# Normalised block with windowed attention, gated delta-rule branch and residual output

A Trainium2 kernel in Tile, and a series of changes to it. Each change is traced through the code, then its result is given.

The kernel first runs `deltanet`, where generators for loading, operands, `inverse`, chains and weights are advanced at most once per slot by `step_slot`, and `launch` starts new ones when state such as `live`, `invbusy` and `chains` allows. Weights and activations are split into fp16 high and low parts so that three matmuls give a product, and the results that later phases need are parked in DRAM tiles such as `hdr`, `zad` and `wod`. The attention phase then goes through four head pairs; each `slot` projects one 128-row tile, scores one queued unit, and finishes units queued earlier. Its last part merges the two branches and applies the output weights read back from `wod`. Semaphores and buffer slots come from the framework, and `Pinned`, when switched on, chains the instructions of an engine in the order in which they are written.

## The inputs

The reference program's inputs, by name, type and shape:

~~~text
x_prompt: float32 [1, 1024, 1024]
x_sample: float32 [1, 2048, 1024]
norm_g: float32 [1, 1024]
w_in: float32 [1, 1024, 6160]
attn_q_norm_g: float32 [1, 64]
attn_k_norm_g: float32 [1, 64]
attn_rpb: float32 [1, 8, 15, 31]
dn_conv_w: float32 [1, 5, 1536]
dn_a_log: float32 [1, 2, 4]
dn_dt_bias: float32 [1, 2, 4]
dn_norm_g: float32 [1, 128]
w_branch_a: float32 [1, 512, 1024]
w_branch_b: float32 [1, 512, 1024]
w_out: float32 [1, 1024, 1024]
~~~

## The kernel

This version passes the check below. Parts that the changes do not touch are left out, as marked.

~~~python
from contextlib import ExitStack
import numpy as np
import concourse.bass as bass
import concourse.tile as tile
from concourse import bass_isa, mybir
F32 = mybir.dt.float32
F16 = mybir.dt.float16
BF16 = mybir.dt.bfloat16
I32 = mybir.dt.int32
AF = mybir.ActivationFunctionType
ALU = mybir.AluOpType
AX = mybir.AxisListType
PSUM = bass.MemoryType.PSUM
DRAM = bass.MemoryType.DRAM
MUL, ADD, SUB, MAX, MIN = ALU.mult, ALU.add, ALU.subtract, ALU.max, ALU.min
D = 1024
EPS = 1e-6
NEG = -1e30
SEQS = (("s", 2048), ("p", 1024))
BLK = 512
NB = 6
QA, KA, VA, ZA, QB, KB, VB, ZB, BA, GA, GB = 0, 512, 1024, 1536, 2048, 2560, 3072, 3584, 4096, 4112, 5136
# ... lines 23 to 34 left out
def emit(nc, tc, x_prompt, x_sample, norm_g, w_in, attn_q_norm_g, attn_k_norm_g, attn_rpb, dn_conv_w, dn_a_log,
         dn_dt_bias, dn_norm_g, w_branch_a, w_branch_b, w_out, cst, y_prompt, y_sample):
    class Pinned:
        def __init__(self, eng, on=False):
            self.eng, self.on, self.last, self.cost = eng, on, None, 0.0
        def pin(self, on):
            self.on, self.last = on, None
        def __getattr__(self, name):
            f = getattr(self.eng, name)
            def call(*a, **k):
# ... lines 45 to 52 left out
                if self.on:
                    if self.last is not None:
                        tc.add_manual_dep(i.ins, self.last.ins.name,
# ... lines 56 to 60 left out
    V, S, G, T, SY = (Pinned(e) for e in (nc.vector, nc.scalar, nc.gpsimd, nc.tensor, nc.sync))
    win = w_in[0]
    def pool(name, bufs=1, side=None, space=None):
# ... lines 64 to 68 left out
        p = tc.tile_pool(name=name, bufs=bufs, **kw)
        return p, p.__enter__()
    def close(p):
        p.__exit__(None, None, None)
    p_dr, dr = pool("dr", space=DRAM)
    p_cp, cp = pool("cp")
    ident = cp.tile([128, 128], F32, name="ident")
    SY.dma_start(ident, cst[:, 0:128])
    pg = cp.tile([128, 1], F32, name="pg")
    def pow2(m, p, s, k, V=V):
        V.tensor_scalar_max(m, m, 1e-30)
        V.tensor_scalar(p.bitcast(I32), m.bitcast(I32), 0x7F800000, None, op0=ALU.bitwise_and)
        V.tensor_scalar(s.bitcast(I32), p.bitcast(I32), -1.0, float((254 + k) << 23), op0=MUL, op1=ADD)
    def rpow(out, in_, halves, n):
        G.tensor_tensor(out, in_, halves[:, 0:1].to_broadcast([128, n]), op=ALU.pow)
    mhalf = cp.tile([128, 1], F32, name="mhalf")
    G.memset(mhalf, -0.5)
    def allmax(sm, m2, m, ps):
        n = m.shape[1]
        for a in range(0, n, ps[2]):
            c = min(ps[2], n - a)
            pm = ps[0].tile([128, ps[2], 128], F32, name="pm", tag=ps[1])
            for i in range(c):
                T.transpose(pm[:, i], m[:, a + i:a + i + 1].to_broadcast([128, 128]), ident)
            V.tensor_reduce(m2[:, a:a + c], pm[:, 0:c], axis=AX.X, op=MAX)
    def amax(m, t):
        V.tensor_reduce(m, t.rearrange("p k c -> p (k c)"), axis=AX.X, op=MAX, apply_absolute_value=True)
    def whl(hi, lo, st, s):
        S.activation(hi, st, AF.Identity, scale=s)
        V.scalar_tensor_tensor(lo, in0=st, scalar=s, in1=hi, op0=MUL, op1=SUB)
    def gemm(ps, whi, wlo, hh, hl, kt=8, c0=0, c1=128, t0=0, t1=512):
        for k in range(kt):
            T.matmul(ps, whi[:, k, c0:c1], hh[:, k, t0:t1], start=(k == 0), stop=False)
            T.matmul(ps, whi[:, k, c0:c1], hl[:, k, t0:t1], start=False, stop=False)
            T.matmul(ps, wlo[:, k, c0:c1], hh[:, k, t0:t1], start=False, stop=(k == kt - 1))
    HB = BLK // 2
    hdr = [dr.tile([128, 2, 2, 8, HB], F16, name=f"hdr{b}") for b in range(NB)]
    obd = [dr.tile([512, BLK], F32, name=f"obd{b}") for b in range(NB)]
    zad = [dr.tile([512, BLK], F32, name=f"zad{b}") for b in range(NB)]
    szd = [dr.tile([512, BLK], F32, name=f"szd{b}") for b in range(NB)]
    gtd = [dr.tile([16, 128, HB], F32, name=f"gtd{i}") for i in range(2 * NB)]
# ... lines 110 to 112 left out
    def opn(*a, **k):
        q, t = pool(*a, **k)
        stk.append(q)
        return t
    abp = cp.tile([128, 8], F32, name="abp")
    pab, po_, sab, so_ = (abp[:, i:i + 1] for i in range(4))
    so4 = abp[:, 7:8]
    wt0 = dr.tile([128, 6 * 1024], F16, name="wt0")
    ud = dr.tile([48, 120, 32], F32, name="ud")
    wod = dr.tile([7, 128, 2, 4, 512], F16, name="wod")
    gg, pq, npq = (cp.tile([128, 1], F32, name=n) for n in ("gg", "pq", "npq"))
    zf = cp.tile([128, 8], F32, name="zf")
    def deltanet():
        SLOTS, UNITS, MOST, FIRST, LAST = 7, 33.5, 3000, (0, 4), (3, 5)
        sm = opn("sm", bufs=4)
        dcp = opn("dcp")
        wdp = opn("wdp", bufs=8)
        slot = opn("slot", bufs=SLOTS)
        wk = opn("wk", bufs=2)
        ps_tr = opn("ps_tr", bufs=2, space=PSUM)
        ps_sc = opn("ps_sc", bufs=3, space=PSUM)
        ps_lv = opn("ps_lv", bufs=1, space=PSUM)
        ps_mm = opn("ps_mm", bufs=2, space=PSUM)
        hp = opn("hp", bufs=2, side="right")
        TR = (ps_tr, "tr", 4)
        sn = 0
        later, mids, ends_ = {}, [], []
        gens = {c: [] for c in "SOIFHW"}
        def at(n, f, *a):
            later.setdefault(sn + n, []).append((f, a))
        def end(f, *a):
            ends_.append((f, a))
        def mid(f, *a):
            mids.append((f, a))
        def go(c, g):
            gens[c].append([sn, g])
        def advance(cs, most=None):
            for c in cs:
                for x in list(gens[c]):
                    if x[0] <= sn and (most is None or max(V.cost, S.cost) < most):
                        r = next(x[1], "end")
                        if r == "end":
                            gens[c].remove(x)
                        else:
                            x[0] = sn + (r or 1)
        def fill(u):
            while T.cost < u:
                if not next(filler, 0):
                    return
        def step_slot():
            nonlocal sn
            T.cost = V.cost = S.cost = 0.0
            for f, a in later.pop(sn, ()):
                f(*a)
            launch()
# ... lines 168 to 174 left out
            for f, a in mids:
                f(*a)
            mids.clear()
            for f, a in ends_:
                f(*a)
            ends_.clear()
            advance("F")
            fill(UNITS)
            sn += 1
        class Tile:
            def __init__(self, kind, i, c, h=0):
                self.kind, self.i, self.c, self.h, self.left, self.w, self.w_, self.half = kind, i, c, h, 12, None, None, 0
        GT = [(GA, GB)[i % 2] + 128 * (i // 2) for i in range(16)]
        gtile = iter([Tile("g", i, c) for i, c in enumerate(GT)])
        OFF = (0, 0, 0, 0, 3, 5, 7, 9)
        streams = [[Tile("r", i, c + 128 * h, h) for h in range(4)] for i, c in ((1, KB), (0, QB), (2, VB))]
        streams += [[Tile("z", i, c + 128 * h, h) for h in range(4)] for i, c in enumerate((ZB, ZA))]
        streams += [[next(gtile) for _ in range(4)] for _ in range(3)]
        for s in streams[:4]:
            s.append(next(gtile))
        tiles = [t for p in range(5) for s in streams for t in s[p:p + 1]]
        NT = len(tiles)
        for n, t in enumerate(tiles):
            t.n = n
        wsc, wfc = (dcp.tile([128, NT + 5], F32, name=n) for n in ("wsc", "wfc"))
        wm2 = dcp.tile([128, NT + 20, 2], F32, name="wm2")
        WD = 1
        c1 = dcp.tile([128, 8], F32, name="c1")
        gs, fba, dng, gm, dngz = c1[:, 0:1], c1[:, 1:2], c1[:, 2:3], c1[:, 3:4], c1[:, 4:8]
        grow = slot.tile([128, D], F32, name="grow", tag="KQ")
        mask = dcp.tile([128, 2, 128], BF16, name="mask")
        mask_ = slot.tile([128, 256], F32, name="mask_", tag="IT")
        ones = dcp.tile([128, 8], F32, name="ones")
        Q64 = dcp.tile([128, 4, 64], F32, name="Q64")
        G.memset(ones, 1.0)
        G.memset(wm2, 0.0)
        G.memset(Q64, 0.0)
        cw = dcp.tile([128, 60], F32, name="cw")
        nal = dcp.tile([128, 8], F32, name="nal")
        dtb = dcp.tile([128, 8], F32, name="dtb")
        def small():
            cwr = wk.tile([60, 128], F32, name="cwr", tag="gr", bufs=1)
# ... lines 217 to 223 left out
            cw_ps = ps_tr.tile([128, 512], F32, name="cw_ps", tag="tr")
# ... lines 225 to 229 left out
        def load_x(g):
            xt = slot.tile([128, D], F32, name="xt", tag="IT")
            SY.dma_start(xt, blk_src[g // 4][128 * (g % 4):128 * (g % 4) + 128, :])
            return xt
        def rms(xt):
            jk = slot.tile([128, D], BF16, name="jk", tag="Vt")
            ss = sm.tile([128, 2], F32, name="ss")
# ... lines 237 to 242 left out
        def normalise(xt, rs):
            V.scalar_tensor_tensor(xt, in0=xt, scalar=rs, in1=grow, op0=MUL, op1=MUL)
        def transposed(xt, hh, t0):
            pts = []
            for half in range(2):
                pt = ps_sc.tile([128, 4, 128], F32, name="pt", tag="sc")
# ... lines 249 to 254 left out
        def low_part(pts, hh, hl, t0):
            for half, pt in enumerate(pts):
                ks = slice(4 * half, 4 * half + 4)
                V.tensor_tensor(hl[:, ks, t0:t0 + 128], pt, hh[:, ks, t0:t0 + 128], op=SUB)
        def half_tiles():
            return tuple(hp.tile([128, 8, HB], F16, name=n) for n in ("hh", "hl"))
# ... lines 261 to 295 left out
        def cols(c, n=128):
            return win[:, c:c + n].rearrange("(k p) c -> p k c", p=128)
        def factors(a, b, ts):
            n = b - a
            m3 = sm.tile([128, 3, 8], F32, name="wma", bufs=2)
# ... lines 301 to 304 left out
            for c in range(0, n, 4):
                pm = ps_tr.tile([128, 4, 128], F32, name="pm", tag="tr")
# ... lines 307 to 323 left out
        def both(g):
            for _ in g:
                pass
        def two(t, st):
            w = wdp.tile([128, 2, 8, 128], F16, name="w")
# ... lines 329 to 333 left out
        def staged(src, k):
            n = src.shape[0] // 256
            st = wk.tile([128, n, src.shape[1]], F32, name="wst", tag="xt", bufs=2)
# ... lines 337 to 343 left out
        def split_tile(t, old, k):
# ... lines 345 to 348 left out
            if t.w_ is None:
                t.w_ = wdp.tile([128, 2, 8, 128], F16, name="w")
# ... lines 351 to 358 left out
        wba = [dcp.tile([128, 8, 16], F16, name=f"wba{i}") for i in range(2)]
        def load_first(t, tag):
            t.st = slot.tile([128, 8, 128], F32, name="wst", tag=tag)
            SY.dma_start(t.st, cols(t.c))
# ... lines 363 to 374 left out
        sb = wk.tile([128, 8, 16], F32, name="sb", tag="raw1")
# ... lines 376 to 382 left out
        def bias_table():
            gq2, gk2 = sm.tile([128, 1], F32, name="gq2", bufs=1), sm.tile([128, 1], F32, name="gk2", bufs=1)
            for j in range(2):
                SY.dma_start(gq2[64 * j:64 * j + 64], attn_q_norm_g[0].rearrange("(p o) -> p o", o=1))
                SY.dma_start(gk2[64 * j:64 * j + 64], attn_k_norm_g[0].rearrange("(p o) -> p o", o=1))
            rp = wk.tile([120, 64], F32, name="rp", tag="gr", bufs=1)
            rp, ng = rp[:, 0:31], rp[:, 32:64]
            SY.dma_start(rp, attn_rpb[0].rearrange("h r c -> (h r) c"))
            G.memset(ng, NEG)
            yield 2
            V.scalar_tensor_tensor(gg, in0=gq2, scalar=0.125, in1=gk2, op0=MUL, op1=MUL)
            V.scalar_tensor_tensor(gq2, in0=gg, scalar=-1.0, in1=gg, op0=MUL, op1=MAX)
            yield
            allmax(sm, gk2, gq2, TR)
            V.tensor_scalar_max(gk2, gk2, 2.0 ** -10)
            pow2(gk2, pq, gq2, 0)
            V.tensor_tensor(gg, gg, gq2, op=MUL)
            V.tensor_scalar_mul(npq, pq, -1.0)
            V.tensor_scalar_mul(rp, rp, gq2[:120])
            for ct in range(3):
                SY.dma_start(ud[16 * ct:16 * ct + 16].rearrange("i r k -> r i k"), ng[:, None, :].to_broadcast([120, 16, 32]))
            yield 3
            for ct, off in enumerate((0, -8, -16)):
                for ci in range(16):
                    w0 = (max(ci - 8, 0), ci, min(8 + ci, 16))[ct]
                    d0 = w0 + off - ci + 15
                    SY.dma_start(ud[16 * ct + ci, :, w0:w0 + 16], rp[:, d0:d0 + 16])
                    if ci % 2:
                        yield
        maxed, facs = [0, 0], [0]
        def weights(k):
            def max_(*a):
                yield from maximum(*a, k)
                maxed[k] += 1
# ... lines 417 to 448 left out
            m1 = sm.tile([128, 2], F32, name="am1", bufs=1)
            V.tensor_reduce(m1[:, 0:1], wm2[:, NT + 1:NT + 9], axis=AX.XY, op=MAX)
            V.tensor_reduce(m1[:, 1:2], wm2[:, NT + 9:NT + 17], axis=AX.XY, op=MAX)
            m3 = sm.tile([128, 3], F32, name="am4", bufs=1)
            V.tensor_reduce(m3, wm2[:, NT + 17:NT + 20], axis=AX.X, op=MAX)
            yield
            m2 = sm.tile([128, 2], F32, name="am2", bufs=1)
            allmax(sm, m2, m1, TR)
            pow2(m2, abp[:, 0:2], abp[:, 2:4], 14)
            V.tensor_scalar_mul(so4, so_, 0.25)
            outs.append(1)
            yield
            m2 = sm.tile([128, 3], F32, name="am3", bufs=1)
            allmax(sm, m2, m3, TR)
            s3 = sm.tile([128, 3], F32, name="as3", bufs=1)
            pow2(m2, abp[:, 4:7], s3, 14)
            for j, c in enumerate((QA, KA, VA)):
                while streams[4 + j][3].left:
                    yield
                wt = wdp.tile([128, 2, 8, 128], F16, name="w")
                sts = [staged(win[:, c:c + 128], i) for i in range(2)]
                yield 2
                for i, st in enumerate(sts):
                    whl(wt[:, 0, 4 * i:4 * i + 4], wt[:, 1, 4 * i:4 * i + 4], st, s3[:, j:j + 1])
                yield 2
                for a in range(2):
                    SY.dma_start(wt0[:, 1024 * (3 * a + j):1024 * (3 * a + j + 1)], wt[:, a].rearrange("p k c -> p (k c)"))
        outs = []
        def out_blocks(k):
            def low(out, x, hi):
                V.scalar_tensor_tensor(out, in0=x, scalar=so4, in1=hi, op0=MUL, op1=SUB)
            for i in range(k, 16, 2):
                p, q = divmod(i, 4)
                st = wk.tile([128, 4, 128], F32, name="wst", tag="raw1", bufs=2)
                for j, (a, b) in enumerate(((0, 1), (0, 0), (1, 0), (1, 1))):
                    r0, c0 = 256 * p + 128 * a, 512 * b + 128 * q
                    SY.dma_start(st[:, j], w_out[0][r0:r0 + 128, c0:c0 + 128])
                yield 1 + WD
                hi, lo = (wk.tile([128, 7, 128], F16, name="wos", tag=t, bufs=2) for t in ("raw0", "raw2"))
                S.activation(hi[:, 0:3], st[:, 1:4], AF.Identity, scale=so4)
                end(low, lo[:, 0:3], st[:, 1:4], hi[:, 0:3])
                yield
                G.tensor_tensor(st[:, 0], st[:, 0], st[:, 1], op=SUB)
                G.tensor_tensor(st[:, 3], st[:, 3], st[:, 0], op=SUB)
                G.tensor_tensor(st[:, 2], st[:, 2], st[:, 3], op=SUB)
                G.tensor_tensor(st[:, 1], st[:, 3], st[:, 1], op=SUB)
                yield
                S.activation(hi[:, 3:7], st, AF.Identity, scale=so4)
                end(low, lo[:, 3:7], st, hi[:, 3:7])
                for j, t in enumerate((hi, lo)):
                    at(1, SY.dma_start, wod[:, :, j, p, 128 * q:128 * q + 128].rearrange("r p c -> p r c"), t)
                yield
        raws, nraw, convdone = {}, {}, set()
        banks, zs, zq = [], [], []
        ba = dcp.tile([128, 8, 16], F32, name="ba")
        def halfbank():
            if not banks:
                t = ps_mm.tile([128, 2, HB], F32, name="pp", tag="mm")
                banks.extend((t[:, 1], t[:, 0]))
            return banks.pop()
        def full(*f):
            zs.append(f)
            if not banks:
                for f in zs:
                    f[0](*f[1:])
                zs.clear()
        def edges(h, b, i, j):
            r = raws[h, b, i]
# ... lines 517 to 529 left out
        def evacuate(t, n, pp):
            b, j = divmod(n, 2)
            f = wfc[:, t.n:t.n + 1]
            if t.kind == "r":
                if j == 0:
                    raws[t.h, b, t.i] = wk.tile([128, BLK + 4], F32, name=f"raw{t.i}")
# ... lines 536 to 540 left out
            th = wk.tile([128, HB], F32, name="thz", bufs=3)
# ... lines 542 to 614 left out
        def tables(u):
            be, al = ba[:, :, 0:8], ba[:, :, 8:16]
            def tl(name, bufs=3):
                return wk.tile([128, 8, 8], F32, name=name, bufs=bufs)
# ... lines 619 to 622 left out
            tmp = slot.tile([128, 8, 128], F32, name="tmp", tag="IT")
# ... lines 624 to 645 left out
            pc = ps_tr.tile([128, 2, 8, 8], F32, name="pc", tag="tr")
# ... lines 647 to 658 left out
            pr = ps_tr.tile([128, 128], F32, name="pr", tag="tr")
            T.transpose(pr[:64, :], gc.rearrange("p a b -> p (a b)"), ident)
            gr = wk.tile([64, 128], F32, name="gr", tag="gr", bufs=1)
# ... lines 662 to 665 left out
            gd = dr.tile([8, 8, 128], F32, name=f"gd{u}")
# ... lines 667 to 672 left out
            def __init__(self, raw, g, acc, tap, dst):
                self.raw, self.g, self.acc, self.tap, self.dst = raw, g, acc, tap, dst
            def rv(self, t):
                return self.raw[:, t:t + BLK].rearrange("p (c t) -> p c t", c=4)
            def w(self, t):
                return cw[:, 12 * t + self.g:12 * t + self.g + 1]
            def start(self):
                S.activation(self.acc, self.rv(0), AF.Identity, scale=self.w(0))
                S.activation(self.tap, self.rv(1), AF.Identity, scale=self.w(1))
                G.tensor_tensor(self.acc, self.acc, self.tap, op=ADD)
            def more(self, t):
                V.scalar_tensor_tensor(self.acc, in0=self.rv(t), scalar=self.w(t), in1=self.acc, op0=MUL, op1=ADD)
            def silu(self):
                th = self.rv(0)
                S.activation(th, self.acc, AF.Tanh, scale=0.5)
            def gate(self):
                V.scalar_tensor_tensor(self.dst, self.rv(0), 1.0, self.acc, ADD, MUL)
        def operands(h, b):
            o = K()
            o.KQ = slot.tile([128, 4, 2, 128], F32, name="KQ")
            o.kh = slot.tile([128, 4, 128], F32, name="kh")
            o.V = slot.tile([128, 4, 128], F32, name="Vt")
            o.P = slot.tile([128, 2, 4, 128], F32, name="P")
            o.IT = slot.tile([128, 2, 4, 128], F32, name="IT")
            o.rq = slot.tile([128, 4], F32, name="rq", bufs=8)
# ... lines 698 to 743 left out
            ptk = ps_tr.tile([128, 4, 128], F32, name="ptk", tag="tr")
            for c in range(4):
                T.transpose(ptk[:, c, :], sk[:, c, :], ident)
            nk = wk.tile([128, 4], F32, name="rqk", bufs=4)
# ... lines 748 to 751 left out
            def rsq(r, x):
                V.tensor_scalar_add(r, x, 4 * EPS)
                rpow(r, r, mhalf, 4)
# ... lines 755 to 761 left out
            pt = ps_tr.tile([128, 4, 128], F32, name="ptk2", tag="tr")
# ... lines 763 to 768 left out
            pn = ps_tr.tile([128, 4, 8], F32, name="pn", tag="tr")
            for c in range(4):
                T.matmul(pn[:, c, :], flat(rqt)[:, c, :], ones, start=True, stop=True)
            nq = wk.tile([128, 4], F32, name="rqk", bufs=4)
# ... lines 773 to 780 left out
            pt = ps_tr.tile([128, 4, 128], F32, name="ptv", tag="tr")
# ... lines 782 to 788 left out
            for c2 in range(2):
                gq = ps_tr.tile([128, 2, 2, 128], F32, name="gq", tag="tr")
# ... lines 791 to 803 left out
            if bi == 0:
                eds[h, b // 2] = dr.tile([2, 8, 4, 32, 32], F32, name=f"ed{h}{b // 2}")
# ... lines 806 to 811 left out
        invdone, invbusy = {}, [False]
        def mm32(out, lhsT, rhs, r, c):
            T.matmul(out, lhsT, rhs, start=True, stop=True, tile_position=(32 * r, 32 * c))
        def inverse(h, it):
            ob = [obs[h, 2 * it], obs[h, 2 * it + 1]]
            ed = eds[h, it]
            rd = dr.tile([2, 8, 4, 32, 32], F32, name=f"rd{h}{it}")
            X = wk.tile([128, 1056], F32, name="X", bufs=1)
            U = wk.tile([128, 1024], F32, name="YT", bufs=1)
            W = wk.tile([128, 704], F32, name="Yo", bufs=1)
# ... lines 822 to 831 left out
            GD = U[:, 0:256].rearrange("p (b c i) -> p b c i", b=4, c=8)
            A16 = U[:, 256:512].rearrange("p (c i) -> p c i", c=16)
            tmp = U[:, 512:1024]
            Y = W[:, 0:512].rearrange("p (c i) -> p c i", c=16)
# ... lines 836 to 843 left out
            def mulsum(out, x, y, n):
                t = tmp[:, 0:n[0] * n[1] * n[2]].rearrange("p (a b c) -> p a b c", a=n[0], b=n[1])
                V.tensor_tensor(t, x, y, op=MUL)
                V.tensor_reduce(out, t, axis=AX.X, op=ADD)
# ... lines 848 to 887 left out
            RR = wk.tile([128, 2, 512], F32, name="RR", tag="X", bufs=1)
# ... lines 889 to 891 left out
            V.transpose(RR[:, 1], RR[:, 0])
            sl = lambda b: slice(32 * b, 32 * b + 32)
            parts = []
            for order in ((0, 0), (1, 1)), ((0, 1), (1, 0)):
                l = []
                for bi, d in order:
                    u = K()
                    u.d, u.E = d, ob[bi].P[:, d]
                    u.Pd, u.Qd = ((Rt, Rc)[x][:, d, 4 * bi:4 * bi + 4, :] for x in (d, 1 - d))
                    u.pairs = ((0, 1), (2, 3)) if d == 0 else ((1, 0), (3, 2))
                    u.qa, u.qb = u.pairs[0] if d == 0 else u.pairs[1]
                    u.A = 0 if d == 0 else 64
                    u.B = 64 - u.A
                    l.append(u)
                parts.append(l)
            for l in parts:
                for u in l:
                    for b in range(4):
                        if b % 2:
                            S.activation(u.E[sl(b), :, sl(b)], u.Pd[sl(b)], AF.Copy)
                        else:
                            V.tensor_copy(u.E[sl(b), :, sl(b)], u.Pd[sl(b)])
            yield
            def level1(l, lv, Z):
                for c in range(4):
                    for u in l:
                        for (a, b) in u.pairs:
                            mm32(lv[sl(b), 0, c, :], u.E[sl(a), c, sl(b)], u.Qd[sl(a), c, :], a, b)
                S.activation(Z, lv[:, 0], AF.Copy)
                for u in l:
                    ca, cb = 32 * u.qa - u.A, 32 * u.qb - u.A
                    V.tensor_copy(Q64[sl(u.qa), :, ca:ca + 32], u.Qd[sl(u.qa)])
                    V.tensor_copy(Q64[sl(u.qb), :, cb:cb + 32], u.Qd[sl(u.qb)])
            def level2(l, lv, Z):
                for c in range(4):
                    for u in l:
                        mm32(lv[sl(u.qb), 2, c, :], u.Pd[sl(u.qb), c, :], Z[sl(u.qb), c, :], u.qb, u.qb)
                for u in l:
                    ca = 32 * u.qa - u.A
                    S.activation(Q64[sl(u.qb), :, ca:ca + 32], lv[sl(u.qb), 2], AF.Copy)
            def level2e(l, lv, Z):
                for c in range(4):
                    for u in l:
                        for (a, b) in u.pairs:
                            mm32(lv[sl(a), 1, c, :], Z[sl(b), c, :], u.Pd[sl(b), c, :], b, a)
                for u in l:
                    for (a, b) in u.pairs:
                        S.activation(u.E[sl(a), :, sl(b)], lv[sl(a), 1], AF.Copy)
            def level3(l, Z2):
                lv = ps_tr.tile([128, 4, 64], F32, name="lv3", tag="tr")
                for c in range(4):
                    for u in l:
                        A, B = u.A, u.B
                        T.matmul(lv[B:B + 64, c, :], u.E[A:A + 64, c, B:B + 64], Q64[A:A + 64, c, :], start=True, stop=True)
                V.tensor_copy(Z2, lv)
            def level4(l, Z2):
                lv = ps_tr.tile([128, 4, 64], F32, name="lv4", tag="tr")
                for c in range(4):
                    for u in l:
                        A, B = u.A, u.B
                        T.matmul(lv[A:A + 64, c, :], Z2[B:B + 64, c, :], u.E[B:B + 64, c, B:B + 64], start=True, stop=True)
                for u in l:
                    V.tensor_copy(u.E[u.A:u.A + 64, :, u.B:u.B + 64], lv[u.A:u.A + 64])
            for l in parts:
                Z = wk.tile([128, 4, 32], F32, name="Z", bufs=1)
                lv = ps_lv.tile([128, 4, 4, 32], F32, name="lv", tag="lv")
                level1(l, lv, Z)
                yield
                level2(l, lv, Z)
                mid(level2e, l, lv, Z)
                yield
                Z2 = wk.tile([128, 4, 64], F32, name="Z2", bufs=1)
                level3(l, Z2)
                yield
                level4(l, Z2)
                yield
            invdone[h, it] = True
            invbusy[0] = False
        visits, live, chains = {}, set(), [0]
        SS = {}
        def chain(h, prompt, d):
# ... lines 973 to 977 left out
            for n, (b, c) in enumerate(cs):
# ... lines 979 to 983 left out
                P, IT = o.P[:, d], o.IT[:, d]
                first_chunk, last_chunk, first_visit = n == 0, n == len(cs) - 1, d == o.d0
                while not first_visit and not o.seen[o.d0] & 1 << c:
                    yield
                M = o.P[:, o.d0, c, :]
                pk = ps_sc.tile([128, 4, 128], F32, name="pk", tag="sc")
                t = wk.tile([128, 128], F32, name="t", bufs=3)
# ... lines 991 to 999 left out
                if not last_chunk:
                    vn2 = wk.tile([128, 128], F32, name="vn2", bufs=3)
                    S.activation(vn2, pk[:, 0], AF.Identity, scale=col(tb.nbeg))
                vn = wk.tile([128, 128], F32, name="vn", bufs=3)
# ... lines 1004 to 1010 left out
                if first_chunk:
                    SS[key] = wk.tile([128, 128], F32, name=f"S{int(prompt)}{d}", bufs=1)
# ... lines 1013 to 1026 left out
        def finish(o):
            M = o.P[:, o.d0]
            ss = sm.tile([128, 4], F32, name="ssf", bufs=2)
# ... lines 1030 to 1033 left out
            a = sm.tile([128, 4], F32, name="af", bufs=4)
# ... lines 1035 to 1043 left out
            pt = ps_tr.tile([128, 4, 128], F32, name="ptf", tag="tr")
# ... lines 1045 to 1055 left out
        def launch():
            l = todo["half"]
            if l and rel.get(l[0] - 2, sn) < sn:
                n = l.pop(0)
                t = half_tiles()
                for i in range(2):
                    SY.dma_start(t[i], hdr[n % 12 // 2][:, i, n % 2])
                at(2, halves.__setitem__, n, t)
            l = todo["op"]
            if l and len(live) < SLOTS and len(gens["H"]) + len(ahead) + len(live) < 6 + (len(rel) > 11) and opstage[0] and nraw.get(l[0], 0) == (6 if l[0][1] in LAST else 9) and \
                    len(tabs) > l[0][1] // 2:
                opstage[0] = 0
                live.add(l[0])
                go("O", operands(*l.pop(0)))
            l = todo["inv"]
            if l and not invbusy[0] and opdone.get((l[0][0], 2 * l[0][1] + 1), sn) < sn:
                invbusy[0] = True
                go("I", inverse(*l.pop(0)))
            if len(outs) == 1 and len(convdone) == 72:
                outs.append(1)
                for k in range(2):
                    go("W", out_blocks(k))
            l = todo["sc"]
            if n_bias and len(rel) > 24:
                go("W", bias_table())
                n_bias.clear()
            if l and chains[0] < 3 and (l[0][0], 2 if l[0][1] else l[0][2]) in invdone:
                chains[0] += 1
                go("S", chain(*l.pop(0)))
        for e in (T, V, S, G, SY):
            e.pin(True)
        pt0 = [s[0] for s in streams]
        t0 = half_tiles()
# ... lines 1089 to 1094 left out
        x2 = [load_x(g) for g in range(2, 5)]
        V.tensor_reduce(gm, grow, axis=AX.X, op=MAX, apply_absolute_value=True)
        pow2(gm, pg, gs, 0)
        rs = [rms(xt) for xt in xs]
# ... lines 1099 to 1146 left out
    oad = [dr.tile([512, BLK], F32, name=f"oad{b}") for b in range(NB)]
    TB = 256
    PIN, LA, SBB, PHB, SQB, QSB, OTB = 7, 2, 4, 2, 3, 2, 1
    PW = [3, 4, 4, 3, 3, 7]
    BTB = 3
    XB = 3
    XS = [5, 9, 13]
# ... lines 1154 to 1161 left out
    NPS = [2, 2, 2, 1]
# ... lines 1163 to 1167 left out
    def bias_tile(h, rt):
        nr = 16 if rt == 1 else 12
        bt = wk.tile([128, 3, nr * 32], F32, name="bt", tag="bt", bufs=BTB)
# ... lines 1171 to 1185 left out
    def pair(hp_):
        w = K()
        w.hp, w.rt, w.q, w.k, w.sq = hp_, None, {}, {}, []
        w.hi, w.lo = (nw.tile([128, 3, 8, 128], F16, name=f"w{n}", tag=f"w{n}") for n in ("hi", "lo"))
        w.vd = dr.tile([48, 64, 256], F16, name=f"vd{hp_}")
        w.p = [None] * 3
        return w
    def pair_scales(w, V):
        fs = []
        for j in range(3):
            fs.append(sm.tile([128, 1], F32, name=f"fn{j}", bufs=2))
            V.tensor_scalar(fs[j], w.p[j], pg, 2.0 ** -3, op0=MUL, op1=MUL)
        w.frow = sm.tile([128, 2, 4], F32, name="frow", bufs=2)
# ... lines 1199 to 1201 left out
        w.fo = sm.tile([128, 1], F32, name="fo", bufs=3)
        V.tensor_tensor(w.fo, fs[2], zf[:, 4 + w.hp:5 + w.hp], op=MUL)
    def load_weights(n, src, hi, lo, done, s=None):
        def load():
            st = ne.tile([128, src.shape[0] // 128, src.shape[1]], F32, name="wst", tag="xt", bufs=XB)
            with tc.issue_after(anchors["last"].ins):
                SY.dma_start(st, src.rearrange("(k p) c -> p k c", p=128))
            if s is None:
                at(1, "dve", biggest, st)
            else:
                at(1, "act", high, st, s)
        def biggest(st):
            m = sm.tile([128, 1], F32, name="wm")
            VP.tensor_reduce(m, st.rearrange("p k c -> p (k c)"), axis=AX.X, op=MAX, apply_absolute_value=True)
            at(0, "pe", spread, st, m)
        def spread(st, m):
            pm = ps_Q.tile([128, 128], F32, name="pm", tag="Q")
            TP.transpose(pm, m.to_broadcast([128, 128]), ident)
            at(0, "dve2", scale, st, pm)
        def scale(st, pm):
            m2 = sm.tile([128, 1], F32, name="wm2")
            VP.tensor_reduce(m2, pm, axis=AX.X, op=MAX)
            ps = sm.tile([128, 2], F32, name="wps", bufs=8)
# ... lines 1225 to 1227 left out
        def high(st, s):
            SP.activation(hi, st, AF.Identity, scale=s)
            at(0, "dve2", low, st, s)
        def low(st, s):
            VP.scalar_tensor_tensor(lo, in0=st, scalar=s, in1=hi, op0=MUL, op1=SUB)
        at(n, "dma", load)
    def next_pair(w):
        def done(j):
            def f(p):
                w.p[j] = p
                if j == 2:
                    pair_scales(w, VP)
            return f
        for j, c in enumerate((QA, KA, VA)):
            load_weights(XS[j], win[:, c + 128 * w.hp:c + 128 * w.hp + 128], w.hi[:, j], w.lo[:, j], done(j))
    TP, VP, SP = Pinned(T, PIN & 1), Pinned(V, PIN & 2), Pinned(S, PIN & 4)
    def proj_mm(w, b, t):
        hh, hl = H[b]
        ts = slice(128 * t, 128 * t + 128)
        pp = ps_mm.tile([128, 384], F32, name="ppn", tag="mm")
        for k in range(8):
            TP.matmul(pp, hh[:, k, ts], w.hi[:, :, k, :], start=(k == 0), stop=False)
            yield
            TP.matmul(pp, hh[:, k, ts], w.lo[:, :, k, :], start=False, stop=False)
            yield
            TP.matmul(pp, hl[:, k, ts], w.hi[:, :, k, :], start=False, stop=(k == 7))
            yield
        at(0, "act", proj_parts, w, b, t, pp)
    def proj_parts(w, b, t, pp):
        qs = ne.tile([128, 384], F32, name="qs", bufs=QSB)
        SP.activation(qs, pp, AF.Copy, scale=2.0 ** -20)
        sq = ne.tile([128, 4, 64], F32, name="sqn", bufs=SQB)
        SP.activation(sq.rearrange("p a b -> p (a b)"), qs[:, 0:256], AF.Square)
        vt = ne.tile([128, 2, 128], F16, name="vt")
        SP.activation(vt[:, 0], qs[:, 256:384], AF.Copy)
        G.tensor_tensor(vt[:, 1], qs[:, 256:384], vt[:, 0], op=SUB)
        def norm():
            ss = sm.tile([128, 4], F32, name="ssn")
# ... lines 1266 to 1280 left out
    def proj_tr(w, b, t2):
        pt = ps_Q.tile([128, 2, 256], F32, name="pqk", tag="Q")
# ... lines 1283 to 1286 left out
        if t2 == 0:
            w.q[b] = tuple(nk.tile([128, BLK], F16, name=n, bufs=5) for n in ("qh", "ql"))
        sq = 0 if b < 4 else 1
        if sq not in w.k:
            w.k[sq] = tuple(nk.tile([128, (2048, 1024)[sq]], F16, name=f"{n}{sq}", bufs=1) for n in ("kh", "kl"))
# ... lines 1292 to 1296 left out
        def high():
            SP.activation(qv(qh), pq_, AF.Identity, scale=gg)
            SP.activation(kh[:, bs], pt[:, 1], AF.Copy)
        def low():
            VP.scalar_tensor_tensor(qv(ql), in0=pq_, scalar=gg, in1=qv(qh), op0=MUL, op1=SUB)
            VP.tensor_tensor(kl[:, bs], pt[:, 1], kh[:, bs], op=SUB)
            nonlocal done
            done += 1
# ... lines 1305 to 1307 left out
    def unit_bias(u):
        if u.w.rt != types[u.b]:
            u.w.rt = types[u.b]
            u.w.bts = [bias_tile(2 * u.w.hp + hd, u.w.rt) for hd in range(2)]
    def unit_scores(u):
# ... lines 1313 to 1317 left out
        if cb == 0:
            w.Os = wk.tile([128, 4, 128], F32, name="Os")
        u.Os = w.Os
        u.vw = wk.tile([128, 4, 256], F16, name="vw", bufs=4)
# ... lines 1322 to 1325 left out
        pS = [ps_S.tile([128, 512], F32, name="pS", tag="S") for _ in range(2)]
# ... lines 1327 to 1331 left out
        u.Sb = [wk.tile([128, 512], F32, name="Sb", bufs=SBB) for _ in range(2)]
        mx = sm.tile([128, 2], F32, name="mx")
# ... lines 1334 to 1336 left out
        u.nm = sm.tile([128, 2], F32, name="nm")
        VP.tensor_tensor(u.nm, mx, npq.to_broadcast([128, 2]), op=MUL)
    def unit_exp(u):
        N = 32 * u.nr
        u.sme = sm.tile([128, 2], F32, name="sme", bufs=4)
# ... lines 1342 to 1344 left out
    def unit_transpose(u, hd):
        w, N = u.w, 32 * u.nr
        if hd == 0:
            u.ph = [wk.tile([128, 512], F16, name="ph", bufs=PHB) for _ in range(2)]
            u.pl = [wk.tile([128, 512], F16, name="pl", bufs=PHB) for _ in range(2)]
            u.pT = [None, None]
        u.pT[hd] = pT = ps_T.tile([128, 512], F32, name="pT", tag="T")
# ... lines 1352 to 1354 left out
    def unit_low(u, hd):
        N = 32 * u.nr
        VP.tensor_tensor(u.pl[hd][:, 0:N], u.pT[hd][:, 0:N], u.ph[hd][:, 0:N], op=SUB)
        if hd:
            u.rs = sm.tile([128, 2], F32, name="rsn")
            VP.reciprocal(u.rs, u.sme)
    def unit_values(u):
        u.po = po = ps_O.tile([128, 2, 2, 64], F32, name="pon", tag="o")
# ... lines 1363 to 1369 left out
    def unit_out(u):
        os = u.Os[:, u.cb].rearrange("p (h e) -> p h e", h=2)
        for hd in range(2):
            SP.activation(os[:, hd], u.po[:, hd, 1], AF.Identity, scale=u.rs[:, hd:hd + 1])
    def unit_sum(u):
        os = u.Os[:, u.cb].rearrange("p (h e) -> p h e", h=2)
        for hd in range(2):
            VP.scalar_tensor_tensor(os[:, hd], in0=u.po[:, hd, 0], scalar=u.rs[:, hd:hd + 1], in1=os[:, hd], op0=MUL, op1=ADD)
    def block_out(u):
        pO = ps_Q.tile([128, BLK], F32, name="pO", tag="Q")
# ... lines 1380 to 1382 left out
        ot = wk.tile([128, BLK], F32, name="otn", bufs=OTB)
        SY.dma_start(ot, dst(zad))
        def gate():
            VP.scalar_tensor_tensor(ot, in0=pO, scalar=u.w.fo, in1=ot, op0=MUL, op1=MUL)
            SY.dma_start(dst(oad), ot)
        at(0, "dve2", gate)
    def branch_weights(n):
        for e in range(8):
            if e % 2 == 0:
                y = h1.tile([128, 2, 2, 2, 4, 128], F16, name=f"y{e}", tag="h", bufs=4)
                for i in range(2):
                    for j in range(2):
                        wy[e + i, j] = y[:, i, j, 0], y[:, i, j, 1]
            for j in range(2):
                load_weights(n + (2 * e + j) * 2 // 3, (w_branch_a, w_branch_b)[j][0][:, 128 * e:128 * e + 128], *wy[e, j], None, sab)
    wy = {}
    H = [None] * NB
    for b in (4, 5, 0, 1, 2, 3):
        H[b] = [(h1 if b > 3 else hr).tile([128, 8, BLK], F16, name=f"r{n}{b}", tag="h", bufs=4 if b > 3 else 8)
                for n in "hl"]
    def load_H(b):
        for j in range(2):
            for i in range(2):
                SY.dma_start(H[b][i][:, :, HB * j:HB * j + HB], hdr[b][:, i, j])
# ... lines 1407 to 1419 left out
    def chunk(i):
        c = K()
        c.i, cs = i, slice(TB * (i % 2), TB * (i % 2) + TB)
        c.pp = pcn.tile([128, 1], F32, name="opp", bufs=4)
        def big(name, *shape):
            return hr.tile([128, *shape], F16 if name == "op" else F32, name=name, tag="h", bufs=8)
        def steps():
# ... lines 1427 to 1437 left out
            m, m2, s = (pcn.tile([128, 1], F32, name=n, bufs=2) for n in ("om", "om2", "osp"))
            VP.tensor_reduce(m, x.rearrange("p a k t -> p (a k t)"), axis=AX.X, op=MAX, apply_absolute_value=True)
            yield
            pm = ps_Q.tile([128, 128], F32, name="pm", tag="Q")
# ... lines 1442 to 1452 left out
        return c
    def parts(hi, lo, src, s):
        SP.activation(hi, src, AF.Identity, scale=s)
        VP.scalar_tensor_tensor(lo, in0=src, scalar=s, in1=hi, op0=MUL, op1=SUB)
    def merged(c, m):
        c.m = []
        for p in range(4):
            th = c.th[p // 2][:, 2 * (p % 2):2 * (p % 2) + 2]
            for e in range(2):
                y = ps_g.tile([128, 2, TB], F32, name="py_", tag="g")
# ... lines 1463 to 1474 left out
    def gated(th, y):
        VP.scalar_tensor_tensor(th, in0=th, scalar=1.0, in1=y, op0=ADD, op1=MUL)
# ... lines 1477 to 1484 left out
    def post():
        while posts:
            f, *x = posts.pop(0)
            f(*x)
# ... lines 1489 to 1496 left out
    def output(c):
# ... lines 1498 to 1500 left out
        fo = pcn.tile([128, 1], F32, name="ofo", bufs=2)
        VP.tensor_tensor(fo, c.pp, fab, op=MUL)
        xt = [wk.tile([128, 2, 512], F32, name="xo", tag="st", bufs=4) for t in range(2)]
        for t in range(2):
            SY.dma_start(xt[t].rearrange("p a b -> p (a b)"), xs[rows[t], :])
        def product(l, r):
            ps = ps_o.tile([128, 512], F32, name="po_", tag="o")
# ... lines 1508 to 1513 left out
        def plus(x, ps, out=None):
            VP.scalar_tensor_tensor(x if out is None else out, in0=ps, scalar=fo, in1=x, op0=MUL, op1=ADD)
        def add(x, u):
            G.tensor_tensor(x, x, u, op=ADD)
        x11, x12, x21, x22 = (xt[t][:, n] for t in range(2) for n in range(2))
        u = wk.tile([128, 2, 512], F32, name="u", tag="st", bufs=4)
# ... lines 1520 to 1548 left out
    def load_block(r, pool):
        wo[r] = pool.tile([128, 2, 4, 512], F16, name=f"wo{r}")
        SY.dma_start(wo[r], wod[r])
# ... lines 1552 to 1554 left out
    later = {}
    def at(n, eng, f, *a):
        later.setdefault((sn + n, eng), []).append((f, a))
    def run(eng):
        for f, a in later.pop((sn, eng), ()):
            f(*a)
    def work(n, mm):
        for _ in range(n):
            next(mm, None)
    def slot(mm):
        nonlocal sn, ripe
        run("dma")
        if units and units[0][0] <= sn:
            unit_bias(units[0][1])
        work(PW[0], mm)
        out = None
        if C:
            out = C.pop(0)
            unit_values(out)
            unit_out(out)
        work(PW[1], mm)
        run("act")
        run("dve")
        t = B.pop(0)[1] if B and B[0][0] <= sn else None
        if out:
            unit_sum(out)
        for hd in range(2):
            if t:
                unit_transpose(t, hd)
                unit_low(t, hd)
            work(PW[2 + hd], mm)
        if t:
            C.append(t)
        run("dve1")
        post()
        for u in E:
            unit_exp(u)
        E.clear()
        if out and out.cb == 3:
            block_out(out)
        run("pe")
        work(PW[4], mm)
        if units and units[0][0] <= sn:
            u = units.pop(0)[1]
            unit_scores(u)
            E.append(u)
            B.append((sn + 2, u))
        run("act2")
        run("dve2")
        split(ripe)
        ripe = sum(x[0] is cs_[0] for x in splits)
        post()
        work(PW[5], mm)
        sn += 1
    cs_ = []
    nwm = lambda p: nw.tile([128, 2, 7, 128], F16, name="mm", tag=("whi", "wlo")[p % 2], bufs=2)
    wkm = lambda p: wk.tile([128, 2, 7, 128], F16, name="mm", bufs=4)
    def begin(i, ns):
        cs_.append(chunk(i))
        def load():
            with tc.issue_after(anchors["last"].ins):
                next(cs_[-1].steps)
        for n, e, f in zip(ns, ("dma", "act", "dve2", "pe", "dve2", "dve2"), (load, *[next] * 5)):
            at(n, e, f, *() if f is load else (cs_[-1].steps,))
    for hp_ in range(4):
        if hp_:
            w = nxt
        if hp_ < 3:
            nxt = pair(hp_ + 1)
            next_pair(nxt)
        for b, ats in ((4, ()), (5, (5, 4)), (0, ()), (1, (0,)), (2, (1,)), (3, (2, 3))):
            if hp_ == 3 and b == 0:
                branch_weights(0)
            for t in range(4):
                if hp_ == 3 and b == 2 and t == 2:
                    begin(order[0], (0, 3, 3, 4, 4, 5))
                mm = proj_mm(w, b, t)
                slot(mm)
                work(1, mm)
            if hp_ == 0 and b in (4, 5, 0, 1):
                with tc.issue_after(anchors[b].ins):
                    load_H((2, 3, None, None, 0, 1)[b])
            for a in ats:
                for cb in range(4):
                    u = K()
                    u.w, u.b, u.cb = w, a, cb
                    units.append((sn + LA, u))
    close(p_mm)
    p_g, ps_g = pool("p_g", bufs=2, side="right", space=PSUM)
    begin(order[1], (0, 3, 4, 5, 5, 6))
    def two_chunks():
        for _ in range(PW[0] + PW[1]):
            yield
        yield from merged(cs_[0], nwm)
        yield from merged(cs_[1], wkm)
    filler = two_chunks()
    n = 0
    while units or B or C or later:
        if ws is None and done == 48:
            early()
        if n == 11:
# ... lines 1656 to 1664 left out
    fab = sm.tile([128, 1], F32, name="fab", bufs=1)
# ... lines 1666 to 1700 left out
_INS = ["x_prompt", "x_sample", "norm_g", "w_in", "attn_q_norm_g", "attn_k_norm_g", "attn_rpb", "dn_conv_w", "dn_a_log",
        "dn_dt_bias", "dn_norm_g", "w_branch_a", "w_branch_b", "w_out"]
_OUTS = [("y_prompt", (1, 1024, 1024)), ("y_sample", (1, 2048, 1024))]
def kernel(**inputs):
# ... lines 1705 to 1709 left out
    aps = {n[3:]: nc.dram_tensor(n, a.shape, mybir.dt.from_np(a.dtype), kind="ExternalInput").ap()
           for n, a in arrays.items()}
    for n, shape in _OUTS:
        aps[n] = nc.dram_tensor(f"out_{n}", shape, F32, kind="ExternalOutput").ap()
# ... lines 1714 to 1718 left out
~~~

## The check

Each version is built for the chip and then run in the instruction-level simulator with its race detector on. The run must end, and the outputs must be finite and agree with the reference within bounds. A version can fail by a data race (a PSUM bank conflict among them), a semaphore race, a deadlock, NaN or inf, wrong values, a read of memory that it has not written, or a refusal by the build. The simulator fills memory that was never written with NaN and refuses most reads of bytes that still belong to an earlier tile. Tile gives a tile its slot at its first write; tiles of one tag take their slots in the order in which the code first writes them, while other ready work may be reordered; a deadlock over slots is found when the kernel is built.

## Change 1, to the kernel above

~~~diff
--- before.py
+++ after.py
@@ -136,14 +136,12 @@
         hp = opn("hp", bufs=2, side="right")
         TR = (ps_tr, "tr", 4)
         sn = 0
-        later, mids, ends_ = {}, [], []
+        later, ends_ = {}, []
         gens = {c: [] for c in "SOIFHW"}
         def at(n, f, *a):
             later.setdefault(sn + n, []).append((f, a))
         def end(f, *a):
             ends_.append((f, a))
-        def mid(f, *a):
-            mids.append((f, a))
         def go(c, g):
             gens[c].append([sn, g])
         def advance(cs, most=None):
@@ -172,9 +170,6 @@
             advance("WH")
             advance("O", MOST)
             fill(0.75 * UNITS)
-            for f, a in mids:
-                f(*a)
-            mids.clear()
             for f, a in ends_:
                 f(*a)
             ends_.clear()
@@ -205,7 +200,7 @@
         mask = dcp.tile([128, 2, 128], BF16, name="mask")
         mask_ = slot.tile([128, 256], F32, name="mask_", tag="IT")
         ones = dcp.tile([128, 8], F32, name="ones")
-        Q64 = dcp.tile([128, 4, 64], F32, name="Q64")
+        Q64 = dcp.tile([128, 2, 4, 64], F32, name="Q64")
         G.memset(ones, 1.0)
         G.memset(wm2, 0.0)
         G.memset(Q64, 0.0)
@@ -912,59 +907,60 @@
                         else:
                             V.tensor_copy(u.E[sl(b), :, sl(b)], u.Pd[sl(b)])
             yield
-            def level1(l, lv, Z):
+            lv = ps_lv.tile([128, 4, 4, 32], F32, name="lv", tag="lv")
+            ZZ = wk.tile([128, 768], F32, name="ZZ", tag="YT", bufs=1)
+            Z = ZZ[:, 0:256].rearrange("p (n c k) -> p n c k", n=2, c=4)
+            Z2 = ZZ[:, 256:768].rearrange("p (n c k) -> p n c k", n=2, c=4)
+            def known(n, l):
+                for u in l:
+                    ca, cb = 32 * u.qa - u.A, 32 * u.qb - u.A
+                    V.tensor_copy(Q64[sl(u.qa), n, :, ca:ca + 32], u.Qd[sl(u.qa)])
+                    V.tensor_copy(Q64[sl(u.qb), n, :, cb:cb + 32], u.Qd[sl(u.qb)])
+            for n, l in enumerate(parts):
                 for c in range(4):
                     for u in l:
                         for (a, b) in u.pairs:
-                            mm32(lv[sl(b), 0, c, :], u.E[sl(a), c, sl(b)], u.Qd[sl(a), c, :], a, b)
-                S.activation(Z, lv[:, 0], AF.Copy)
-                for u in l:
-                    ca, cb = 32 * u.qa - u.A, 32 * u.qb - u.A
-                    V.tensor_copy(Q64[sl(u.qa), :, ca:ca + 32], u.Qd[sl(u.qa)])
-                    V.tensor_copy(Q64[sl(u.qb), :, cb:cb + 32], u.Qd[sl(u.qb)])
-            def level2(l, lv, Z):
+                            mm32(lv[sl(b), n, c, :], u.E[sl(a), c, sl(b)], u.Qd[sl(a), c, :], a, b)
+            S.activation(Z, lv[:, 0:2], AF.Copy)
+            known(0, parts[0])
+            yield
+            for n, l in enumerate(parts):
                 for c in range(4):
                     for u in l:
-                        mm32(lv[sl(u.qb), 2, c, :], u.Pd[sl(u.qb), c, :], Z[sl(u.qb), c, :], u.qb, u.qb)
-                for u in l:
-                    ca = 32 * u.qa - u.A
-                    S.activation(Q64[sl(u.qb), :, ca:ca + 32], lv[sl(u.qb), 2], AF.Copy)
-            def level2e(l, lv, Z):
+                        mm32(lv[sl(u.qb), 2 + n, c, :], u.Pd[sl(u.qb), c, :], Z[sl(u.qb), n, c, :], u.qb, u.qb)
+            lve = ps_tr.tile([128, 4, 4, 32], F32, name="lve", tag="tr")
+            for n, l in enumerate(parts):
                 for c in range(4):
                     for u in l:
                         for (a, b) in u.pairs:
-                            mm32(lv[sl(a), 1, c, :], Z[sl(b), c, :], u.Pd[sl(b), c, :], b, a)
+                            mm32(lve[sl(a), n, c, :], Z[sl(b), n, c, :], u.Pd[sl(b), c, :], b, a)
+            for u in parts[0]:
+                ca = 32 * u.qa - u.A
+                S.activation(Q64[sl(u.qb), :, :, ca:ca + 32], lv[sl(u.qb), 2:4], AF.Copy)
+            for n, l in enumerate(parts):
                 for u in l:
                     for (a, b) in u.pairs:
-                        S.activation(u.E[sl(a), :, sl(b)], lv[sl(a), 1], AF.Copy)
-            def level3(l, Z2):
-                lv = ps_tr.tile([128, 4, 64], F32, name="lv3", tag="tr")
+                        (S.activation if n else V.tensor_copy)(u.E[sl(a), :, sl(b)], lve[sl(a), n], *((AF.Copy,) if n else ()))
+            known(1, parts[1])
+            yield
+            lv3 = ps_tr.tile([128, 2, 4, 64], F32, name="lv3", tag="tr")
+            for n, l in enumerate(parts):
                 for c in range(4):
                     for u in l:
                         A, B = u.A, u.B
-                        T.matmul(lv[B:B + 64, c, :], u.E[A:A + 64, c, B:B + 64], Q64[A:A + 64, c, :], start=True, stop=True)
-                V.tensor_copy(Z2, lv)
-            def level4(l, Z2):
-                lv = ps_tr.tile([128, 4, 64], F32, name="lv4", tag="tr")
+                        T.matmul(lv3[B:B + 64, n, c, :], u.E[A:A + 64, c, B:B + 64], Q64[A:A + 64, n, c, :], start=True, stop=True)
+            V.tensor_copy(Z2, lv3)
+            yield
+            lv4 = ps_tr.tile([128, 2, 4, 64], F32, name="lv4", tag="tr")
+            for n, l in enumerate(parts):
                 for c in range(4):
                     for u in l:
                         A, B = u.A, u.B
-                        T.matmul(lv[A:A + 64, c, :], Z2[B:B + 64, c, :], u.E[B:B + 64, c, B:B + 64], start=True, stop=True)
+                        T.matmul(lv4[A:A + 64, n, c, :], Z2[B:B + 64, n, c, :], u.E[B:B + 64, c, B:B + 64], start=True, stop=True)
+            for n, l in enumerate(parts):
                 for u in l:
-                    V.tensor_copy(u.E[u.A:u.A + 64, :, u.B:u.B + 64], lv[u.A:u.A + 64])
-            for l in parts:
-                Z = wk.tile([128, 4, 32], F32, name="Z", bufs=1)
-                lv = ps_lv.tile([128, 4, 4, 32], F32, name="lv", tag="lv")
-                level1(l, lv, Z)
-                yield
-                level2(l, lv, Z)
-                mid(level2e, l, lv, Z)
-                yield
-                Z2 = wk.tile([128, 4, 64], F32, name="Z2", bufs=1)
-                level3(l, Z2)
-                yield
-                level4(l, Z2)
-                yield
+                    V.tensor_copy(u.E[u.A:u.A + 64, :, u.B:u.B + 64], lv4[u.A:u.A + 64, n])
+            yield
             invdone[h, it] = True
             invbusy[0] = False
         visits, live, chains = {}, set(), [0]
~~~

The change runs both parts of `inverse` through each level together, doubling `Q64`, putting `Z` and `Z2` in one tile `ZZ` of tag `YT`, and dropping `mids`. Two things are to be checked: whether no view of `U` is needed once `ZZ` takes its slot, and whether the one copy of `lv[sl(u.qb), 2:4]` into `Q64`, looped over `parts[0]`, puts both parts' blocks where `lv3` expects them.

`U` has `name="YT"`, one slot of 1024 fp32 columns, and `ZZ` uses 768 of them. The views `GD`, `A16` and `tmp` are named in no printed line after `RR`. After `V.transpose(RR[:, 1], RR[:, 0])` the levels read `u.E`, `u.Pd`, `u.Qd`, `Q64`, `Z`, `Z2` and PSUM; `Rt` and `Rc`, 2 × 8 × 32 columns each, are the size of `RR`'s halves, in tag "X". `invbusy[0] = False` stands after the last `Z2` matmul, so the next `U` follows `ZZ`. The slot changes hands cleanly.

Each entry of `parts` holds one `u` with `d == 0` and one with `d == 1`. Their (`u.qa`, `u.qb`, `ca`) are (0, 1, 0) and (3, 2, 32) in both parts. Level 2 therefore writes quadrants 1 and 2 of `lv` index 2 and index 3, and one copy of `2:4` moves both to the same columns of `Q64[:, 0]` and `Q64[:, 1]`.

`known` fills the diagonal blocks, and the memset zeros stay at quadrant 0, columns 32–63, and quadrant 3, columns 0–31. Each `lv3` matmul thus reads its own part's complete triangle.

Verdict: it passes the check.

Result: the version passed the check.

## Change 2, to the kernel above

~~~diff
--- before.py
+++ after.py
@@ -1614,7 +1614,7 @@
         def load():
             with tc.issue_after(anchors["last"].ins):
                 next(cs_[-1].steps)
-        for n, e, f in zip(ns, ("dma", "act", "dve2", "pe", "dve2", "dve2"), (load, *[next] * 5)):
+        for n, e, f in zip(ns, ("dma", "dve", "pe", "dve2", "dve2"), (load, *[next] * 4)):
             at(n, e, f, *() if f is load else (cs_[-1].steps,))
     for hp_ in range(4):
         if hp_:
@@ -1622,12 +1622,12 @@
         if hp_ < 3:
             nxt = pair(hp_ + 1)
             next_pair(nxt)
-        for b, ats in ((4, ()), (5, (5, 4)), (0, ()), (1, (0,)), (2, (1,)), (3, (2, 3))):
+        for b, ats in ((4, ()), (5, (4,)), (0, ()), (1, (0,)), (2, (1,)), (3, (2, 3, 5))):
             if hp_ == 3 and b == 0:
                 branch_weights(0)
             for t in range(4):
-                if hp_ == 3 and b == 2 and t == 2:
-                    begin(order[0], (0, 3, 3, 4, 4, 5))
+                if hp_ == 3 and b == 3 and t == 2:
+                    begin(order[0], (0, 4, 4, 4, 5))
                 mm = proj_mm(w, b, t)
                 slot(mm)
                 work(1, mm)
~~~

The change gives `begin` five stages instead of six, starts the first chunk one block later, and queues block 5's attention units after those of blocks 2 and 3. Two things are to be checked: whether block 5's scores read `kh1`, `kl1`, `qh` and `ql` before the next pair's tiles need those slots, and whether five calls on `steps`, on the named engines, carry out all of a chunk's preparation.

Counting a pair's 24 slots from 0, block 5 is projected at slots 4–7 and block 3 at 20–23. `slot` scores one unit, due `LA = 2` slots after queueing, so blocks 2 and 3 take slots 26–33 and block 5 now takes 34–37. Formerly block 5's units were due from slot 10 on tiles of slots 4 and 5, so `proj_tr` and its `high` follow their tiles by five slots at most. The next pair's block 4 has its first tiles at 24 and 25: by slot 30 it writes a new `kh1`, declared `bufs=1`, which block 5 still needs.

`PIN = 7` pins S, which stops at `SP.activation(kh[:, bs], pt[:, 1], AF.Copy)`; `pqk` keeps its "Q" bank, which `pO` also wants. Slots 31–34 each take a `ppn` emptied by `qs` and a `pon` read by `unit_out`, both on S: nine banks with `pqk`, against eight in PSUM. T stops before block 5's scores, whose reads alone free the old `kh1`. The circle is closed.

`begin` first runs at `hp_ == 3`, three pair changes on, so its five stages play no part.

Verdict: it deadlocks.

Result: the version deadlocked.

~~~text
DeadlockException: Deadlock detected!
Tile bt_25762 (needed by I-25763, InstMemset from kernel.py::45) is waiting for a slot of tag 'bt' (without tag= or offset=, a tile's tag is its name) of pool 'nwk' (bufs=3); all of that tag's slots are held by bt_24849, bt_24859, bt_25752.
Tile otn_26079 (needed by I-26080, InstDMACopy from kernel.py::45) is waiting for a slot of tag 'otn' (without tag= or offset=, a tile's tag is its name) of pool 'nwk' (bufs=1); all of that tag's slots are held by otn_25603.
Tile kh1_25488 (needed by I-25514, InstActivation from kernel.py::45) is waiting for a slot of tag 'kh1' (without tag= or offset=, a tile's tag is its name) of pool 'nk' (bufs=1); all of that tag's slots are held by kh1_23553.
[cut]
~~~

## Change 3, on top of change 1

~~~diff
--- before.py
+++ after.py
@@ -940,7 +940,7 @@
             for n, l in enumerate(parts):
                 for u in l:
                     for (a, b) in u.pairs:
-                        (S.activation if n else V.tensor_copy)(u.E[sl(a), :, sl(b)], lve[sl(a), n], *((AF.Copy,) if n else ()))
+                        (S.activation if n else V.tensor_copy)(u.E[sl(a), :, sl(b)], lv[sl(a), 2 + n], *((AF.Copy,) if n else ()))
             known(1, parts[1])
             yield
             lv3 = ps_tr.tile([128, 2, 4, 64], F32, name="lv3", tag="tr")
~~~

The change makes the copies into the off-diagonal blocks of `u.E` read `lv[sl(a), 2 + n]` where they read `lve[sl(a), n]`. Two things are to be checked: whether `lv[:, 2:4]` has been written by a matmul on every quadrant `sl(a)` that is copied, and whether the values copied into `u.E` are the products of `Z` and `u.Pd` that `lv3` and `lv4` need.

The level-2 matmuls write `lv[sl(u.qb), 2 + n, c, :]`. `u.qb` is 1 for `u.d == 0` and 2 for `u.d == 1`, and each part holds one of each, so indices 2 and 3 of `lv` are written on partitions 32–95 only. Level 1 fills indices 0 and 1. The changed copies take `a` from `u.pairs`: 0 and 2 for `u.d == 0`, 1 and 3 for `u.d == 1`. The first copy, with `n` 0 and pair `(0, 1)`, reads `lv[sl(0), 2]`, partitions 0–31, which no matmul into this tile has written. Quadrant 3 is equally empty. The simulator refuses the read there; a chip would copy old PSUM contents into `u.E`, so the harm is real.

On quadrants 1 and 2 a second fault follows. `lv` holds `u.Pd` transposed times `Z`, made for `Q64`, while `u.E` needs `Z` transposed times `u.Pd`, which stands in `lve` and is no longer read. For `u.d == 0`, quadrant 2 even belongs to the other `u`. The unwritten read is met first, before any output is compared.

Verdict: it reads memory that it has not written, or goes out of bounds.

Result: the version read memory that it had not written, or went out of bounds.

~~~text
RuntimeError: Attempt to read data for psum tensor lv_3729 (id: 118) accessed memory that's uninitialized
~~~
